# A change to a kernel

A Trainium2 kernel in raw Bass. Each change is traced through the code before it is run; then its result is given, and at the end why.

## The inputs

From the reference program:

~~~python
D_MODEL = 1024
BATCH = 1
SEQ = 256
DEPTH = 4
N_MIXERS = 3
HEAD_DIM = 64
N_HEADS = D_MODEL // HEAD_DIM
MIX_WIDTH = N_HEADS * HEAD_DIM
ROT_DIM = HEAD_DIM // 4
ROPE_THETA = 500000.0
Q_BLOCK = 128
IDX_HEADS = 8
IDX_DIM = 64
IDX_ROT = IDX_DIM // 4
TOPK_MAX = 256
DSA_BLOCK = 32
FOX_HEADS = N_HEADS
MLA_HEADS = N_HEADS
MLA_NOPE = 64
MLA_ROPE = 32
MLA_V = 64
Q_LORA = 384
KV_LORA = 256
D_FF = 2816
ALPHA = (2.0 * DEPTH) ** 0.25
BETA = (8.0 * DEPTH) ** -0.25
LN_EPS = 1e-5
RMS_EPS = 1e-6
N_DSA = (DEPTH + 2) // 3
N_FOX = (DEPTH + 1) // 3
N_MLA = DEPTH // 3
DSA_IN = 3 * MIX_WIDTH + IDX_HEADS * IDX_DIM + IDX_DIM + IDX_HEADS
FOX_IN = 3 * MIX_WIDTH + FOX_HEADS
MLA_IN = Q_LORA + KV_LORA + MLA_ROPE
DEPTH_2 = 1
ATTN_SCALE = HEAD_DIM ** -0.5
SWA_HEADS = 8
SWA_KV_HEADS = 2
SWA_WINDOW = 128
SWA_Q = SWA_HEADS * HEAD_DIM
SWA_KV = SWA_KV_HEADS * HEAD_DIM
SSM_WIDTH = 512
SSM_GROUP = 16
SSM_GROUPS = SSM_WIDTH // SSM_GROUP
SSM_STATE = 64
DT_MIN = 0.001
def setup_inputs(seed=0):
    out = dict(first_inputs(seed))
    for name, value in second_inputs(seed + 1).items():
        if name != "x":
            out[name + "_2"] = value
    return out
def setup_inputs(seed=0):
    import zlib
    import numpy as np
    out = dict(_drawn_inputs(seed))
    spreads = {}
    factors = {'mla_q_norm_g': 8.0,
     'mla_kv_norm_g': 8.0,
     'norm_mix_2': 5.933,
     'sinks_2': 44.072,
     'lam_re_2': 64.0,
     'lam_im_2': 37.856,
     'log_step_2': 39.736,
     'b_re_2': 54.056,
     'b_im_2': 53.712,
     'c_re_2': 54.224,
     'c_im_2': 53.064,
     'norm_ffn_2': 8.699,
     'norm_final_2': 7.992}
    for name, (base, spread) in spreads.items():
        noise = np.random.default_rng([zlib.crc32(name.encode()), seed]).standard_normal(out[name].shape)
        drawn = base * np.exp(spread * noise) if base else spread * noise
        out[name] = __import__('jax').numpy.asarray(drawn.astype(out[name].dtype))
    for name, factor in factors.items():
        out[name] = (out[name] * factor).astype(out[name].dtype)
    return out
~~~

## The kernel

This version passes the check below. Parts that the changes do not touch are left out, as marked.

~~~python
from contextlib import ExitStack
import numpy as np
import concourse.bass as bass
from concourse import mybir
F32 = mybir.dt.float32
F32R = mybir.dt.float32r
ALU = mybir.AluOpType
ACT = mybir.ActivationFunctionType
AX_X = mybir.AxisListType.X
P = 128
S = 256
NT = S // P
DM = 1024
KT = DM // P
DEPTH = 4
NH = 16
DH = 64
# ... lines 18 to 20 left out
QL, KVL, RP = 384, 256, 32
MD = DH + RP
# ... lines 23 to 31 left out
MLA_IN = QL + KVL + RP
# ... lines 33 to 41 left out
def tables():
    q = np.arange(P)[:, None]
    ident = np.eye(P, dtype=np.float32)
# ... lines 45 to 83 left out
def stages_plan():
    plan = [dict(kind="init", c=2 * ALPHA)]
    for layer in range(DEPTH):
        mix = ("dsa", "fox", "mla", "dsa")[layer]
# ... lines 88 to 117 left out
    for n, st in enumerate(plan):
# ... lines 119 to 144 left out
    slot, before, nth, ahead = [], [], [], []
# ... lines 146 to 160 left out
        self.eng, self.sem, self.n = eng, sem, 0
# ... lines 162 to 169 left out
def build(nc, a, out, plan, n_units):
    T = tables()
    with ExitStack() as ctx:
# ... lines 173 to 175 left out
        def sem(name):
            if name not in sems:
                sems[name] = ctx.enter_context(nc.semaphore(name))
            return sems[name]
# ... lines 180 to 185 left out
        xT = sb("xT", [P, KT, S])
        xh = sb("xh", [P, KT, S], F32R)
        xl = sb("xl", [P, KT, S], F32R)
# ... lines 189 to 191 left out
        xn = sb("xn", [P, NT, DM])
# ... lines 193 to 197 left out
        qkT = sb("qkT", [P, 4, 4 * P])
# ... lines 199 to 206 left out
        cum = sb("cum", [P, S], F32R)
        pick = sb("pick", [P, NH], F32R)
        bias = sb("bias", [P, 3 * P])
        acc = sb("acc", [P, 3 * P])
        ident = sb("ident", [P, P])
# ... lines 212 to 218 left out
        gains = sb("gains", [P, P])
# ... lines 220 to 227 left out
        rstd = sb("rstd", [P, NT, 2])
# ... lines 229 to 241 left out
        kr = sb("kr", [P, NT, RP])
        zf = gt[:, 0, 0:3 * NT * NH].rearrange("p (n t h) -> p n t h", n=3, t=NT)
        m8z = gt[:, 1, 0:3 * NT * NH].rearrange("p (n t h) -> p n t h", n=3, t=NT)
        ps = ctx.enter_context(nc.psum_tensor("ps", [P, 8, 512], F32))
        y = ps[:, 0:4, :].rearrange("p (t n) c -> p t n c", t=NT)
        def tb(st, t, k):
# ... lines 248 to 254 stand in the diff
            return t[:, :, :].rearrange("p a b -> p (a b)")[:, 0:512].rearrange("p (r s) -> p r s", r=2)
        def bc(ap, axis, shape):
            return ap.unsqueeze(axis).broadcast_to(shape)
# ... lines 258 to 265 left out
        def turns_at(st, i):
            if st["mix"] == "mla":
# ... lines 268 to 271 left out
        def turn_nth(st, i):
            if st["mix"] == "mla":
                return i + max(i - 1, 0)
            return i // 2 + max(2 * (i // 2) - 1, 0)
# ... lines 276 to 278 left out
        def qk_slot(st, i, k=0):
            return 2 * (i % 2) + k if st["mix"] == "mla" else i % 4
# ... lines 281 to 317 left out
        def split_hi(act, v):
            for u in range(split_to["hi"], min(v + 1, n_units)):
                w = widths[u]
                act.wait_ge(sem(f"loaded{slot[u]}"), 16 * nth[u])
                act.activation(hi(u)[:, 0:w], raw[:, (slot[u] + 1) % SLOTS, 0:w], ACT.Copy).then_inc(sem("hi_ready"), 1)
            split_to["hi"] = max(split_to["hi"], v + 1)
        def split_lo(dve, v):
            for u in range(split_to["lo"], min(v + 1, n_units)):
                w = widths[u]
                dve.wait_ge(sem("hi_ready"), u + 1)
                dve.tensor_tensor(lo(u)[:, 0:w], raw[:, (slot[u] + 1) % SLOTS, 0:w], hi(u)[:, 0:w].bitcast(F32),
                                  ALU.subtract).then_inc(sem("lo_ready"), 1)
            split_to["lo"] = max(split_to["lo"], v + 1)
        def unit_ready(pe, u):
            pe.wait_ge(sem("lo_ready"), u + 1)
# ... lines 333 to 408 left out
        slot, before, nth, ahead, sines_u = ring(plan, [src.shape[2] if len(src.shape) == 4 else 1 for src in units])
# ... lines 410 to 417 left out
        def attn_ahead(st, i):
            u, q = st["u"], i // 2
            if st["mix"] == "col":
                last = u + 3 + min(i, 2) if i < 3 else u + 5
            elif st["mix"] == "mla":
                last = u + 3 * q + 4 + i % 2
            else:
                last = unit_of(st, q + 1, 2) if i % 2 == 0 else unit_of(st, q + 2, 1)
            return min(last, st["end"]) + ahead[u]
# ... lines 427 to 430 left out
        def feature_major(pe, o, u, c0, kts, width, h=None, l=None):
# ... lines 432 to 436 left out
        def token_major(pe, o, u, c0, n, t, ks, width, k0=0, first=True, final=True, only=None):
            for i, k in enumerate(ks):
                if only is not None and i != only:
                    continue
                c = i * width + c0
                last = mm3(pe, o, xh[:, k0 + k, t * P:(t + 1) * P], xl[:, k0 + k, t * P:(t + 1) * P],
                           hi(u)[:, c:c + n], lo(u)[:, c:c + n], first and i == 0, final and i == len(ks) - 1)
            return last
        def down(pe, u, src, k0, t, c, ns=range(2)):
            for n in ns:
                c0 = c * DM + n * 512
# ... lines 448 to 455 left out
        def residual(pe, cx_ready, t, ks=range(KT)):
# ... lines 457 to 470 left out
            sp.dma_start(ident[:, :], nc.inline_tensor(T["ident"], name="ident_table").ap()).then_inc(sem("x_loaded"), 16)
# ... lines 472 to 506 left out
        def _(pool):
# ... lines 508 to 526 left out
            for st in plan:
# ... lines 528 to 530 left out
                if kind in ("norm", "final"):
                    for t in range(NT):
                        pool.wait_ge(sem("var_ready"), b("var_ready", 0) + t + 1)
                        pool.tensor_tensor(rstd[:, t, 0:1], ve[:, t, 0:1], mhalf[:, 0:1], ALU.pow).then_inc(sem("rstd_ready"), 1)
# ... lines 535 to 552 left out
                if kind == "ffn" and st["u"] == sines_u:
# ... lines 554 to 556 left out
                    A, Bk, C = (v.rearrange("p (j s) -> p j s", j=4) for v in (xn[:, 0, :], xn[:, 1, :], flat[:, 0:1024]))
# ... lines 558 to 585 left out
                if kind == "latent":
                    for t in range(NT):
                        pool.wait_ge(sem("la_var"), t + 1)
                        pool.tensor_tensor(rstd[:, t, :], ve[:, t, :], mhalf[:, :], ALU.pow).then_inc(sem("la_rstd"), 1)
                    pool.wait_ge(sem("la_kr"), 1)
                    rope(kr[:, :, :].unsqueeze(2), 0, RP // 2, rope_m, NT, 1, ropes)
                    pool.wait_ge(sem("rope_done"), ropes + 2)
                    for q in range(2):
                        ktm = tm(q)[:, NT * 4 * MD:].rearrange("p (t h d) -> p t h d", t=NT, h=4)
                        pool.tensor_copy(ktm[:, :, :, DH:MD], bc(kr[:, :, :], 2, [P, NT, 4, RP])).then_inc(sem("la_krope"), 1)
                if kind == "attn":
# ... lines 597 to 604 left out
                    def scale(g):
# ... lines 606 to 608 left out
                        pool.tensor_tensor(pr[:, h, P:], pr[:, h, P:], rs[:, h, 1:2].broadcast_to([P, S]), ALU.mult).then_inc(sem("p_ready"), 1)
# ... lines 610 to 616 left out
        def _(act):
# ... lines 618 to 620 left out
            def steps(part):
# ... lines 622 to 624 left out
                if part == 1:
# ... lines 626 to 631 left out
                    act.activation(prm[:, CO, :], prm[:, T0, :], ACT.Sin, scale=-1.0, bias=halfpi[:, :]).then_inc(sem("prm_act"), 1)
            for st in plan:
                kind, B, u = st["kind"], st["base"], st["u"]
                b = B.get
                def normal(t):
                    act.wait_ge(sem("nmr_ready"), b("nmr_ready", 0) + t + 1)
                    act.activation(xn[:, t, 0:512], y[:, t, 0, :], ACT.Identity, bias=nmr[:, t:t + 1],
                                   scale=rstd[:, t, 0:1]).then_inc(sem("xn_act"), 1)
                def turned(t):
                    tok = slice(t * P, (t + 1) * P)
                    for h in range(2):
# ... lines 643 to 656 left out
                        act.activation(xh[:, 4 * h:4 * h + 4, tok], xT[:, 4 * h:4 * h + 4, tok], ACT.Copy).then_inc(sem("xh_ready"), 1)
                    if st.get("keep"):
                        act.wait_ge(sem("xn_dve"), b("xn_dve") + t + 1)
                        act.activation(x2[:, t, :], y[:, t, :, :].rearrange("p n c -> p (n c)"), ACT.Copy).then_inc(sem("kept"), 1)
# ... lines 661 to 677 left out
                if kind == "ffn":
                    A, D = ffn_units(u)
                    for i in range(FIT):
# ... lines 681 to 684 left out
                        for t in range(NT):
                            if t == 0:
                                act.wait_ge(sem("h0_done"), b("h0_done", 0) + i + 1)
                            else:
                                act.wait_ge(sem("unit_used"), A(i) + 2)
# ... lines 690 to 698 left out
                        act.activation(oh[:, c:c + 2, :], ps[:, 6, :].rearrange("p (c s) -> p c s", c=2), ACT.Copy).then_inc(sem("gh_ready"), 1)
                    split_hi(act, D(FIT - 2) + ahead[u])
                if kind == "index":
                    n = st["j"]
                    for t in range(NT):
# ... lines 704 to 708 left out
                        act.activation(by_half(t), ps[:, t, :].rearrange("p (m c) -> p m c", m=2), ACT.Copy).then_inc(sem("ix_moved"), 1)
                    split_hi(act, u + 2 + ahead[u])
                    act.wait_ge(sem("ix_t"), 3 * n + 3)
                    act.activation(qkT[:, 1, :], ps[:, 6, :], ACT.Copy).then_inc(sem("ix_q1"), 1)
                    split_hi(act, u + 3 + ahead[u])
                    for h in range(8):
# ... lines 715 to 717 left out
                        act.activation(pr[:, h % 2, :], ps[:, 3 + h % 2, 0:3 * P], ACT.Relu, scale=0.125).then_inc(sem("ix_relu"), 1)
                if kind == "forget":
                    for t in range(NT):
                        split_hi(act, u + t + ahead[u])
                        act.wait_ge(sem("unit_used"), u + 2)
                        act.activation(halves(0, t), ps[:, t, :].rearrange("p (m c) -> p m c", m=2), ACT.Copy).then_inc(sem("qk_moved"), 1)
                    split_hi(act, u + 2 + ahead[u])
                    act.wait_ge(sem("fg_z"), 1)
                    act.activation(m8z[:, 0], zf[:, 0], ACT.Abs).then_inc(sem("fg_a"), 1)
                    act.wait_ge(sem("fg_a"), 1)
                    act.activation(m8z[:, 1], m8z[:, 0], ACT.Exp, scale=-1.0).then_inc(sem("fg_a"), 1)
# ... lines 729 to 737 stand in the diff
                    sc = (D ** -0.5)
                    def copies(q):
                        act.wait_ge(sem("unit_used"), unit_of(st, q, 1) + 1)
                        for t in range(NT):
                            act.activation(halves(q, t), ps[:, t, :].rearrange("p (m c) -> p m c", m=2), ACT.Copy).then_inc(sem("qk_moved"), 1)
                    def keys(q):
                        act.wait_ge(sem("unit_used"), unit_of(st, q, 2) + 1)
                        src = ps[:, 2, :].rearrange("p (t g d) -> p t g d", t=NT, g=4)[:, :, 0:2, :]
                        for n in range(2):
                            act.activation(kd(q)[:, :, :, n, :], src, ACT.Copy).then_inc(sem("qk_moved"), 1)
                    def latents(q, j):
                        act.wait_ge(sem("unit_used"), unit_of(st, q, j) + 1)
                        if j == 0:
                            o = tm(q)[:, 0:NT * 4 * MD].rearrange("p (t c) -> p t c", t=NT)
                            act.activation(o, ps[:, 0:2, 0:384], ACT.Copy).then_inc(sem("qk_moved"), 1)
                        else:
                            o = tm(q)[:, NT * 4 * MD:].rearrange("p (t h d) -> p t h d", t=NT, h=4)
                            src = ps[:, 2, :].rearrange("p (t h d) -> p t h d", t=NT, h=2)[:, :, :, 0:DH]
                            act.activation(o[:, :, 2 * j - 2:2 * j, 0:DH], src, ACT.Copy).then_inc(sem("qk_moved"), 1)
                    def turned_qk(i):
                        act.wait_ge(sem("x_filled1"), b("x_filled1", 0) + turn_nth(st, i) + 1)
                        n = MD if mla else P
                        act.activation(qkT[0:n, qk_slot(st, i, 1 if mla else 0), :], ps[0:n, 6, :], ACT.Copy).then_inc(sem("x_moved1"), 1)
                    def exps(g):
# ... lines 762 to 765 left out
                        act.activation(pr[:, h, 0:P], s_sb[:, h, 0:P], ACT.Exp, bias=nb[:, h, 0:1],
                                       scale=sc, accum_out=sm[:, h, 0:1])
                        act.activation(pr[:, h, P:], s_sb[:, h, P:], ACT.Exp, bias=nb[:, h, 1:2],
                                       scale=sc, accum_out=sm[:, h, 1:2]).then_inc(sem("exp_done"), 1)
                    def turned_p(i):
                        act.wait_ge(sem("x_filled1"), b("x_filled1", 0) + pturn_nth(st, i) + 1)
                        act.activation(pT[:, 1, :], ps[:, 6, 0:3 * P], ACT.Copy).then_inc(sem("x_moved1"), 1)
                    def outp(i):
                        act.wait_ge(sem("av_done"), b("av_done", 0) + 2 * i + 2)
                        act.activation(oh[:, i, :], ps[:, 7, 0:S], ACT.Copy).then_inc(sem("oh_ready"), 1)
# ... lines 776 to 782 left out
                    else:
# ... lines 784 to 790 left out
                        if not col:
                            split_hi(act, unit_of(st, 2, 0))
                    exps(0)
                    exps(1)
                    if not mla:
                        split_hi(act, u + 4 if col else unit_of(st, 2, 1))
                    for i in range(NP):
# ... lines 798 to 803 left out
                            keys(1)
                        for n in turns_at(st, i):
                            if mla or n % 2:
                                turned_qk(n)
# ... lines 808 to 820 stand in the diff
                    for m in range(2):
                        act.wait_ge(sem("unit_used"), u + m + 1)
                        act.activation(qk_tm[:, 512 * m:512 * m + 512], ps[:, m, :], ACT.Copy).then_inc(sem("u_moved"), 1)
                        split_hi(act, u + m + ahead[u])
                    act.wait_ge(sem("angles"), 1)
                    for m, o in enumerate((xn[:, :, :].rearrange("p t c -> p (t c)"), xT[:, :, :].rearrange("p k s -> p (k s)"))):
# ... lines 827 to 829 left out
                        act.activation(o, o, ACT.Sin, scale=-1.0, bias=halfpi[:, :]).then_inc(sem("trig"), 1)
                    act.activation(sines[:, :], sines[:, :], ACT.Sin).then_inc(sem("trig"), 1)
                if kind == "ssm":
# ... lines 833 to 839 left out
                    def gelu(q):
# ... lines 841 to 845 left out
                        act.activation(bh[:, q, :], acc[:, 0:S], ACT.Copy).then_inc(sem("gel_hi"), 1)
# ... lines 847 to 851 left out
                if kind == "glu":
# ... lines 853 to 856 left out
                    for m in range(2):
                        act.wait_ge(sem("glu_made"), m + 1)
                        act.activation(bh[:, 2 * m:2 * m + 2, :], qkT[:, m, :].rearrange("p (k s) -> p k s", k=2), ACT.Copy).then_inc(sem("glu_hi"), 1)
                if kind == "branches":
# ... lines 861 to 868 left out
                    for m in range(4):
# ... lines 870 to 872 left out
                        act.activation(xh[:, 2 * m:2 * m + 2, :], xT[:, 2 * m:2 * m + 2, :], ACT.Copy).then_inc(sem("mix_hi"), 1)
                if kind == "ff":
# ... lines 875 to 877 left out
                    def high(i, j, k0):
# ... lines 879 to 881 left out
                        act.activation(oh[:, 2 * j:2 * j + 2, :], xT[:, 2 * j:2 * j + 2, :], ACT.Copy).then_inc(sem("fh_ready"), 1)
# ... lines 883 to 893 left out
        def _(dve):
# ... lines 895 to 899 left out
            def steps(part):
# ... lines 901 to 912 left out
                if part == 2:
# ... lines 914 to 926 left out
                    tt(R_(PHL), R_(PHR), R_(PHH), ALU.subtract).then_inc(sem("prm_ready"), 1)
# ... lines 928 to 949 left out
            for st in plan:
                kind, B, u = st["kind"], st["base"], st["u"]
                b = B.get
                def stats(t):
# ... lines 954 to 965 left out
                    dve.scalar_tensor_tensor(out=nmr[:, t:t + 1], in0=mv[:, t, 0:1], scalar=0.0 if "rms" in st else -1.0,
                                             in1=rstd[:, t, 0:1], op0=ALU.mult, op1=ALU.mult).then_inc(sem("nmr_ready"), 1)
# ... lines 968 to 970 left out
                def turned(t):
                    tok = slice(t * P, (t + 1) * P)
# ... lines 973 to 984 left out
                    for h in range(2):
                        dve.wait_ge(sem("xh_ready"), b("xh_ready", 0) + 2 * t + h + 1)
                        dve.tensor_tensor(xl[:, 4 * h:4 * h + 4, tok], xT[:, 4 * h:4 * h + 4, tok],
                                          xh[:, 4 * h:4 * h + 4, tok].bitcast(F32), ALU.subtract).then_inc(sem("xl_ready"), 1)
# ... lines 989 to 1002 left out
                if kind == "final":
                    dve.wait_ge(sem("gain_in"), 16)
                    for t in range(NT):
# ... lines 1006 to 1008 left out
                        dve.tensor_tensor(xn[:, t, :], xn[:, t, :], sines[:, 0:DM], ALU.mult).then_inc(sem("out_ready"), 1)
                if kind == "ffn":
                    A, D = ffn_units(u)
                    for i in range(FIT):
# ... lines 1013 to 1023 left out
                        dve.tensor_tensor(ol[:, c:c + 2, :], ps[:, 6, :].rearrange("p (c s) -> p c s", c=2),
                                          oh[:, c:c + 2, :].bitcast(F32), ALU.subtract).then_inc(sem("gl_ready"), 1)
# ... lines 1026 to 1028 left out
                if kind == "index":
# ... lines 1030 to 1043 left out
                    dve.tensor_copy(qkT[:, 0, :], ps[:, 5, :]).then_inc(sem("ix_k"), 1)
# ... lines 1045 to 1068 left out
                if kind == "forget":
                    for m in range(2):
                        split_lo(dve, u + m + ahead[u])
# ... lines 1072 to 1076 left out
                    split_lo(dve, u + 2 + ahead[u])
                    ch.wait()
                    dve.wait_ge(sem("fg_l"), 1)
                    dve.tensor_tensor(zf[:, 2], zf[:, 1], m8z[:, 2], ALU.subtract).then_inc(sem("fg_lf"), 1)
                    dve.wait_ge(sem("fg_cum"), 1)
# ... lines 1082 to 1089 stand in the diff
                        else:
                            dve.wait_ge(sem("unit_used"), u + 3)
                        for n, w in enumerate((QL, KVL)):
                            ch.link(dve.bn_stats(st6[:, t, n, :], ps[:, 2 * t + n, 0:w]))
                        ch.wait()
                        for n in range(2):
                            ch.link(dve.bn_aggr(mv[:, n, :], st6[:, t, n, :]))
                        ch.wait()
                        ch.link(dve.tensor_tensor(ve[:, t, :], mv[:, :, 0], mv[:, :, 0], ALU.mult))
                        ch.wait()
# ... lines 1100 to 1118 stand in the diff
                    def turned_qk(i):
                        dve.wait_ge(sem("x_filled0"), b("x_filled0", 0) + turn_nth(st, i) + 1)
                        n = MD if mla else P
                        dve.tensor_copy(qkT[0:n, qk_slot(st, i), :], ps[0:n, 5, :]).then_inc(sem("x_moved0"), 1)
                    def mask_of(g):
                        if not col:
                            return bias if st["mix"] == "dsa" else causal
                        if g >= 2:
                            dve.wait_ge(sem("masked"), b("masked", 0) + g - 1)
# ... lines 1128 to 1133 left out
                    def front(g):
                        h = g % 2
                        mask = mask_of(g)
                        dve.wait_ge(sem("s_filled"), b("s_filled", 0) + g + 1)
# ... lines 1138 to 1143 left out
                        last.then_inc(sem("masked"), 1)
                        dve.wait_ge(sem("masked"), b("masked", 0) + g + 1)
# ... lines 1146 to 1161 left out
                    def low(i):
                        dve.wait_ge(sem("oh_ready"), b("oh_ready", 0) + i + 1)
                        dve.tensor_tensor(ol[:, i, :], ps[:, 7, 0:S], oh[:, i, :].bitcast(F32), ALU.subtract).then_inc(sem("ol_ready"), 1)
# ... lines 1165 to 1188 left out
                    else:
                        split_lo(dve, u + 2 if col else unit_of(st, 1, 0))
                        turned_qk(0)
                        if not col:
                            split_lo(dve, unit_of(st, 1, 1))
                    front(0)
                    front(1)
                    if not mla:
                        split_lo(dve, u + 3 if col else unit_of(st, 1, 2))
                        values(0)
                        split_lo(dve, u + 4 if col else unit_of(st, 2, 0))
                    for i in range(NP):
# ... lines 1201 to 1203 left out
                        for n in turns_at(st, i):
                            if mla or n % 2 == 0:
                                turned_qk(n)
                        if i + 1 < NP:
# ... lines 1208 to 1213 stand in the diff
                            values(1)
# ... lines 1215 to 1221 stand in the diff
                    for m in range(2):
                        split_lo(dve, u + m + ahead[u])
                if kind == "ssm":
                    ch.step(dve.memset(flat[:, :], 0.0))
# ... lines 1226 to 1228 left out
                    def build_z(q):
                        if q:
                            dve.wait_ge(sem("bt_turned"), q)
                        for r in range(2):
                            for half in range(2):
                                for j, o in enumerate(shifted(Z, r, half)):
                                    last = dve.tensor_copy(o, bb[half * 64:half * 64 + 64, r, 4 * q + j, :])
                        last.then_inc(sem("z_built"), 1)
                    def build_cl(q):
# ... lines 1238 to 1240 left out
                        for r in range(2):
                            for half in range(2):
                                for j, o in enumerate(shifted(CL, r, half)):
                                    c0 = r * P + 32 * j + 16 * half
# ... lines 1245 to 1252 left out
                    def glow(q):
                        dve.wait_ge(sem("gel_hi"), q + 1)
                        dve.tensor_tensor(bl[:, q, :], acc[:, 0:S], bh[:, q, :].bitcast(F32), ALU.subtract).then_inc(sem("gel_lo"), 1)
# ... lines 1256 to 1259 left out
                    for n in range(16):
# ... lines 1261 to 1267 left out
                        dve.tensor_tensor(wv[:, 1, :], ta[:, 1, :], tb2[:, 0, :], ALU.subtract).then_inc(sem("w_made"), 1)
# ... lines 1269 to 1284 left out
                if kind == "glu":
                    for m in range(2):
                        dve.wait_ge(sem("glu_sig"), m + 1)
                        sv = (sg, gt)[m][:, :, :].rearrange("p a s -> p (a s)")
                        dve.tensor_tensor(qkT[:, m, :], sv, ps[:, m, :], ALU.mult).then_inc(sem("glu_made"), 1)
                    for m in range(2):
                        dve.wait_ge(sem("glu_hi"), m + 1)
                        dve.tensor_tensor(bl[:, 2 * m:2 * m + 2, :], qkT[:, m, :].rearrange("p (k s) -> p k s", k=2),
                                          bh[:, 2 * m:2 * m + 2, :].bitcast(F32), ALU.subtract).then_inc(sem("glu_lo"), 1)
                if kind == "branches":
                    tmp = rt[:, :, :].rearrange("p a c -> p (a c)")
                    for J in range(2):
                        for m in range(3):
                            split_lo(dve, u + 9 * J + m + ahead[u])
                        for g in range(6 * J, 6 * J + 6):
                            jj, m = (g % 6) // 3, g % 3
                            mix = xT[:, 4 * J + 2 * jj:4 * J + 2 * jj + 2, :].rearrange("p k s -> p (k s)")
# ... lines 1302 to 1305 left out
                            dve.tensor_tensor(mix if m == 0 else tmp, sv, ps[:, 2 * m + jj, :], ALU.mult).then_inc(sem("gate_used"), 1)
# ... lines 1307 to 1315 left out
                    for m in range(4):
                        dve.wait_ge(sem("mix_hi"), m + 1)
                        dve.tensor_tensor(xl[:, 2 * m:2 * m + 2, :], xT[:, 2 * m:2 * m + 2, :],
                                          xh[:, 2 * m:2 * m + 2, :].bitcast(F32), ALU.subtract).then_inc(sem("mix_lo"), 1)
                if kind == "ff":
                    def square(j, k0):
                        dve.wait_ge(sem("relu_done"), k0 + 1)
                        r = flat[:, 512 * j:512 * j + 512].rearrange("p (k s) -> p k s", k=2)
                        dve.tensor_tensor(xT[:, 2 * j:2 * j + 2, :], r, r, ALU.mult).then_inc(sem("sq_done"), 1)
                    def low(j, k0):
                        dve.wait_ge(sem("fh_ready"), k0 + 1)
                        dve.tensor_tensor(ol[:, 2 * j:2 * j + 2, :], xT[:, 2 * j:2 * j + 2, :],
                                          oh[:, 2 * j:2 * j + 2, :].bitcast(F32), ALU.subtract).then_inc(sem("fl_ready"), 1)
# ... lines 1329 to 1338 left out
        def _(pe):
# ... lines 1340 to 1357 left out
            for st in plan:
                kind, B, u, prev = st["kind"], st["base"], st["u"], st["prev"]
                b = B.get
                def x_ready(t, h):
                    pe.wait_ge(sem("xl_ready"), b("xl_ready") - 3 + 2 * t + h)
                if kind == "ffn":
                    A, D = ffn_units(u)
# ... lines 1365 to 1396 left out
                    for i in range(1, FIT):
# ... lines 1398 to 1411 left out
                        if u == 0 and i == 2:
# ... lines 1413 to 1416 left out
                            pe.transpose(ps[:, 7, 128:256], brow[:, :], ident[:, :]).then_inc(sem("g_t"), 1)
# ... lines 1418 to 1433 left out
                if kind == "index":
# ... lines 1435 to 1447 left out
                    for t in range(NT):
                        last = token_major(pe, ps[:, 2, t * 72:t * 72 + 72], u + 2, 0, 72, t, range(KT), 72)
                    used(last)
                if kind == "forget":
                    for t in range(NT):
                        for m in range(2):
                            x_ready(t, m)
                            unit_ready(pe, u + m)
                            last = token_major(pe, ps[:, t, :], u + m, 0, 512, t, range(4), 512, k0=4 * m, first=m == 0, final=m == 1)
                            if t:
                                used(last)
                            elif m == 0:
                                turn_norm(prev, 1)
                    unit_ready(pe, u + 2)
                    for t in range(NT):
# ... lines 1463 to 1487 stand in the diff
                    D = MD if mla else DH
                    last_q = NG - 1
                    op = st["next"]["u"]
                    tms = [tm(q)[:, 0:2 * NT * 4 * D].rearrange("p (a t h d) -> p a t h d", a=2, t=NT, h=4) for q in range(NG)]
                    def wide(q, j, t):
                        v = unit_of(st, q, j)
                        if t == 0:
                            unit_ready(pe, v)
                            if q and j == 0:
                                pe.wait_ge(sem("qk_moved"), b("qk_moved", 0) + (4 if col else 2 * q))
                        last = token_major(pe, ps[:, t, :], v, 0, 512, t, range(4), 512, k0=4 * j, first=j == 0, final=j == 1)
                        if t:
                            used(last)
                    def narrow(q, t, ks=range(KT)):
# ... lines 1502 to 1529 left out
                    def bank_free(k, nth):
                        if nth:
                            pe.wait_ge(sem(f"x_moved{k}"), b(f"x_moved{k}", 0) + nth)
                    def turn(i):
# ... lines 1534 to 1542 left out
                        for k in range(2 if mla else 1):
                            bank = turn_bank(st, i, k)
                            bank_free(bank, turn_nth(st, i))
                            for n, (aq, t) in enumerate(((0, 0), (0, 1), (1, 0), (1, 1))):
                                o = ps[0:MD if mla else P, 5 + bank, n * P:(n + 1) * P]
# ... lines 1548 to 1552 left out
                                elif col:
                                    src = kd(q // 2)[:, t, q % 2, :, :].rearrange("p n d -> p (n d)")
                                else:
                                    src = tms[q][:, aq, t, 2 * m:2 * m + 2, :].rearrange("p h d -> p (h d)")
# ... lines 1557 to 1578 stand in the diff
                            pe.wait_ge(sem("p_ready"), b("p_ready", 0) + 2 * i + h + 1)
                            for n in range(3):
                                last = pe.transpose(ps[:, 5 + h, n * P:(n + 1) * P], pr[:, h, n * P:(n + 1) * P], ident[:, :])
                            last.then_inc(sem(f"x_filled{h}"), 1)
                    def values(i):
# ... lines 1584 to 1588 left out
                        for h in range(2):
                            pe.wait_ge(sem(f"x_moved{h}"), b(f"x_moved{h}", 0) + pturn_nth(st, i) + 1)
                            o = ps[DH * h:DH * h + DH, 7, 0:S]
# ... lines 1592 to 1600 left out
                    if col:
                        for t in range(NT):
                            for j in range(2):
                                x_ready(t, j)
                                unit_ready(pe, u + j)
                                last = token_major(pe, ps[:, t, :], u + j, 0, 512, t, range(4), 512, k0=4 * j, first=j == 0, final=j == 1)
# ... lines 1607 to 1610 left out
                        narrow(0, 0)
                        narrow(0, 1)
                        turn(0)
                        turn(1)
# ... lines 1615 to 1620 stand in the diff
                        pe.wait_ge(sem("la_krope"), 2)
                        latent_q(1, 0)
                        latent_q(1, 1)
                        turn(0)
                        scores(0)
                    else:
                        if st["mix"] == "dsa":
# ... lines 1628 to 1633 left out
                            for t in range(NT):
                                last = pe.transpose(ps[:, 7, t * P:(t + 1) * P], kid[:, t, :], ident[:, :])
# ... lines 1636 to 1643 left out
                            for h in range(8):
                                t, k = h // 4, h % 4
                                last = token_major(pe, ps[:, t, :], unit_of(st, 0, 1), 0, 512, t, range(4), 512, k0=4, first=False,
                                                   final=True, only=k)
# ... lines 1648 to 1892 left out
                if kind == "ff":
# ... lines 1894 to 1906 left out
                    for t in range(NT):
                        for n in range(2):
                            pe.matmul(y[:, t, n, :], ident[:, :], x2[:, t, n * 512:(n + 1) * 512], start=True, stop=False,
                                      skip_group_check=True)
# ... lines 1911 to 1950 left out
~~~

## The check

Each version is built for the chip and then run in the instruction-level simulator with its race detector on. The run must end, and the outputs must be finite and agree with the reference within bounds. A version can fail by a data race, a semaphore race, a deadlock, NaN or inf, wrong values, a read of memory that it has not written, or a refusal by the build. The simulator fills memory that was never written with NaN and refuses most reads of bytes that still belong to an earlier tile.

## Change 1, to the kernel above

~~~diff
--- before.py
+++ after.py
@@ -248,7 +248,9 @@
             first = 1 if t and st["next"]["kind"] == "ffn" else 4
             bank = (first, 5, 6, 7)[k // 2]
             return ps[:, bank, (k % 2) * P:(k % 2 + 1) * P]
-        G = {"qn": 112, "kvn": 115}
+        def latent_bank(t, k):
+            bank = ((5, 6), (7, 4))[t][k // 3]
+            return ps[:, bank, (k % 3) * P:(k % 3 + 1) * P]
         def by_half(t):
             return qk_tm[:, 0:1024].rearrange("p (m t c) -> p t m c", m=2, t=NT)[:, t]
         def s_flat(t):
@@ -729,9 +731,19 @@
                     act.wait_ge(sem("fg_a"), 2)
                     act.activation(m8z[:, 2], m8z[:, 1], ACT.Ln, bias=1.0).then_inc(sem("fg_l"), 1)
                 if kind == "latent":
-                    split_hi(act, u + 2 + ahead[u])
-                    act.wait_ge(sem("la_c"), 5)
-                    act.activation(xh[:, 0:5, :], xT[:, 0:5, :], ACT.Copy).then_inc(sem("la_ch"), 1)
+                    split_hi(act, u + ahead[u])
+                    for t in range(NT):
+                        tok = slice(t * P, (t + 1) * P)
+                        act.wait_ge(sem("la_rstd"), t + 1)
+                        act.activation(xn[:, t, QL:QL + KVL], ps[:, 2 * t + 1, 0:KVL], ACT.Identity, scale=rstd[:, t, 1:2]).then_inc(sem("la_cn"), 1)
+                        act.wait_ge(sem("la_t"), 2 * t + 2)
+                        for k in (3, 4):
+                            last = act.activation(xT[:, k, tok], latent_bank(t, k), ACT.Identity, scale=gains[:, 112 + k:113 + k])
+                        last.then_inc(sem("la_c"), 1)
+                        act.wait_ge(sem("la_c"), 2 * t + 2)
+                        act.activation(xh[:, 0:5, tok], xT[:, 0:5, tok], ACT.Copy).then_inc(sem("la_ch"), 1)
+                        if t == 0:
+                            split_hi(act, u + 1 + ahead[u])
                 if kind == "attn":
                     mla, col = st["mix"] == "mla", st["mix"] == "col"
                     D = MD if mla else DH
@@ -808,13 +820,13 @@
                         if mla and q + 1 < NG:
                             latents(q + 1, 1 + i % 2)
                         turned_p(i)
+                        split_hi(act, attn_ahead(st, i))
                         if i + 1 < NP:
                             exps(2 * i + 2)
                             exps(2 * i + 3)
                         if mla and i % 2 and q + 2 < NG:
                             latents(q + 2, 0)
                         outp(i)
-                        split_hi(act, attn_ahead(st, i))
                 if kind in ("oproj", "oproj2"):
                     split_hi(act, u + 2 + ahead[u])
                 if kind == "ssm_in":
@@ -1082,8 +1094,7 @@
                     ch.step(dve.tensor_copy(cum[0:16, :], ps[0:16, 7, 0:S]))
                     dve.tensor_tensor(cum[32:48, :], ps[0:16, 7, 0:S], cum[0:16, :].bitcast(F32), ALU.subtract).then_inc(sem("fg_sel"), 1)
                 if kind == "latent":
-                    for m in range(3):
-                        split_lo(dve, u + m + ahead[u])
+                    split_lo(dve, u - 1 + ahead[u])
                     def var(t):
                         if t == 0:
                             dve.wait_ge(sem("la_x0"), 1)
@@ -1100,19 +1111,26 @@
                         ch.link(dve.tensor_tensor(ve[:, t, :], ve[:, t, :], mv[:, :, 1], ALU.add))
                         ch.wait()
                         dve.tensor_scalar(ve[:, t, :], ve[:, t, :], RMS_EPS, None, ALU.add).then_inc(sem("la_var"), 1)
+                    def scaled(t):
+                        dve.wait_ge(sem("la_rstd"), t + 1)
+                        dve.tensor_scalar(xn[:, t, 0:QL], ps[:, 2 * t, 0:QL], rstd[:, t, 0:1], None, ALU.mult).then_inc(sem("la_cn"), 1)
+                    def moved(t):
+                        tok = slice(t * P, (t + 1) * P)
+                        dve.wait_ge(sem("la_t"), 2 * t + 1)
+                        for k in range(3):
+                            last = dve.tensor_scalar(xT[:, k, tok], latent_bank(t, k), gains[:, 112 + k:113 + k], None, ALU.mult)
+                        last.then_inc(sem("la_c"), 1)
+                        dve.wait_ge(sem("la_ch"), t + 1)
+                        dve.tensor_tensor(xl[:, 0:5, tok], xT[:, 0:5, tok], xh[:, 0:5, tok].bitcast(F32), ALU.subtract).then_inc(sem("la_cl"), 1)
                     var(0)
+                    scaled(0)
+                    split_lo(dve, u + ahead[u])
+                    moved(0)
                     var(1)
                     dve.tensor_copy(kr[:, :, :], ps[:, 1:4:2, 256:288]).then_inc(sem("la_kr"), 1)
-                    for t in range(NT):
-                        dve.wait_ge(sem("la_rstd"), t + 1)
-                        dve.tensor_scalar(xn[:, t, 0:QL], ps[:, 2 * t, 0:QL], rstd[:, t, 0:1], None, ALU.mult)
-                        dve.tensor_scalar(xn[:, t, QL:QL + KVL], ps[:, 2 * t + 1, 0:KVL], rstd[:, t, 1:2], None, ALU.mult).then_inc(sem("la_cn"), 1)
-                    dve.wait_ge(sem("la_t"), 1)
-                    for k in range(5):
-                        dve.tensor_scalar(xT[:, k, :], ps[:, 5 + k // 2, (k % 2) * S:(k % 2 + 1) * S],
-                                          gains[:, 112 + k:113 + k], None, ALU.mult).then_inc(sem("la_c"), 1)
-                    dve.wait_ge(sem("la_ch"), 1)
-                    dve.tensor_tensor(xl[:, 0:5, :], xT[:, 0:5, :], xh[:, 0:5, :].bitcast(F32), ALU.subtract).then_inc(sem("la_cl"), 1)
+                    scaled(1)
+                    split_lo(dve, u + 1 + ahead[u])
+                    moved(1)
                 if kind == "attn":
                     mla, col = st["mix"] == "mla", st["mix"] == "col"
                     D = MD if mla else DH
@@ -1208,6 +1226,7 @@
                             front(2 * i + 2)
                             front(2 * i + 3)
                         turned_p(i)
+                        split_lo(dve, attn_ahead(st, i))
                         if mla and q + 1 < NG:
                             latent_values(q + 1, 1 + i % 2)
                         if col and i == 2:
@@ -1215,7 +1234,6 @@
                         if not mla and not col and i % 2 == 0 and q + 1 < NG:
                             values(q + 1)
                         low(i)
-                        split_lo(dve, attn_ahead(st, i))
                 if kind in ("oproj", "oproj2"):
                     split_lo(dve, u + 2 + ahead[u])
                 if kind in ("ssm_in", "glu"):
@@ -1463,25 +1481,31 @@
                         last = token_major(pe, ps[:, 3, t * 16:t * 16 + 16], u + 2, 0, 16, t, range(KT), 16)
                     used(last)
                 if kind == "latent":
+                    def latents(t, m, ks):
+                        x_ready(t, int(m > 0))
+                        unit_ready(pe, u + m)
+                        for n, (c0, w) in enumerate(((0, QL), (QL, KVL + RP))):
+                            last = token_major(pe, ps[:, 2 * t + n, 0:w], u + m, c0, w, t, range(len(ks)), MLA_IN,
+                                               k0=ks[0], first=m == 0, final=m == 2)
+                        return last
+                    def turn_latents(t):
+                        pe.wait_ge(sem("la_cn"), 2 * t + 2)
+                        for k in range(5):
+                            last = pe.transpose(latent_bank(t, k), xn[:, t, k * P:(k + 1) * P], ident[:, :])
+                            if k in (2, 4):
+                                last.then_inc(sem("la_t"), 1)
+                    parts = list(enumerate((range(0, 3), range(3, 6), range(6, 8))))
                     for t in range(NT):
-                        for m, ks in enumerate((range(0, 3), range(3, 6), range(6, 8))):
-                            x_ready(t, int(m > 0))
-                            unit_ready(pe, u + m)
-                            for n, (c0, w) in enumerate(((0, QL), (QL, KVL + RP))):
-                                last = token_major(pe, ps[:, 2 * t + n, 0:w], u + m, c0, w, t, range(len(ks)), MLA_IN,
-                                                   k0=ks[0], first=m == 0, final=m == 2)
+                        for m, ks in parts:
+                            last = latents(t, m, ks)
                             if t:
                                 used(last)
                             elif m == 2:
                                 last.then_inc(sem("la_x0"), 1)
                             elif m == 0:
                                 turn_norm(prev, 1)
-                    pe.wait_ge(sem("la_cn"), 2)
-                    for k in range(5):
-                        for t in range(NT):
-                            last = pe.transpose(ps[:, 5 + k // 2, (k % 2) * S + t * P:][:, 0:P],
-                                                xn[:, t, k * P:(k + 1) * P], ident[:, :])
-                    last.then_inc(sem("la_t"), 1)
+                            if t and m == 1:
+                                turn_latents(0)
                     pe.wait_ge(sem("la_cl"), 1)
                 if kind == "attn":
                     mla, col = st["mix"] == "mla", st["mix"] == "col"
@@ -1557,22 +1581,36 @@
                                 last = pe.transpose(o, src, ident[:, :])
                             last.then_inc(sem(f"x_filled{bank}"), 1)
                     def scores(i):
-                        for h in range(2):
-                            g = 2 * i + h
+                        fox = st["mix"] == "fox"
+                        spans = ((0, P, 0, P), (P, 3 * P, P, S))
+                        def dots(h, c0, c1, q0, q1):
+                            A = qkT[0:MD, qk_slot(st, i, h), :] if mla else qkT[DH * h:DH * h + DH, qk_slot(st, i), :]
+                            return pe.matmul(ps[:, 3 + h, c0:c1], A[:, q0:q1], A[:, S:S + c1 - c0], start=True, stop=not fox,
+                                             skip_group_check=fox)
+                        if i and not mla:
+                            pe.wait_ge(sem("masked"), b("masked", 0) + 2 * i)
+                        for h in range(2 if mla else 1):
                             bank = turn_bank(st, i, h)
-                            if mla or h == 0:
-                                pe.wait_ge(sem(f"x_moved{bank}"), b(f"x_moved{bank}", 0) + turn_nth(st, i) + 1)
-                            A = qkT[0:MD, qk_slot(st, i, h), :] if mla else qkT[DH * h:DH * h + DH, qk_slot(st, i), :]
-                            if g >= 2:
-                                pe.wait_ge(sem("masked"), b("masked", 0) + g - 1)
-                            o = ps[:, 3 + h, :]
-                            fox = st["mix"] == "fox"
-                            for c0, c1, qa, ka in ((0, P, A[:, 0:P], A[:, S:S + P]), (P, 3 * P, A[:, P:S], A[:, S:])):
-                                last = pe.matmul(o[:, c0:c1], qa, ka, start=True, stop=not fox)
-                                if fox:
-                                    row = pick[:, g:g + 1].broadcast_to([P, P])
-                                    last = pe.matmul(o[:, c0:c1], row, cum[:, 0:c1 - c0], start=False, stop=True)
-                            last.then_inc(sem("s_filled"), 1)
+                            pe.wait_ge(sem(f"x_moved{bank}"), b(f"x_moved{bank}", 0) + turn_nth(st, i) + 1)
+                            if mla:
+                                if i:
+                                    pe.wait_ge(sem("masked"), b("masked", 0) + 2 * i + h - 1)
+                                for span in spans:
+                                    last = dots(h, *span)
+                                last.then_inc(sem("s_filled"), 1)
+                        if not mla:
+                            for span in spans:
+                                for h in range(2):
+                                    last = dots(h, *span)
+                                    if not fox and span[0]:
+                                        last.then_inc(sem("s_filled"), 1)
+                        if fox:
+                            for h in range(2):
+                                row = pick[:, 2 * i + h:2 * i + h + 1].broadcast_to([P, P])
+                                for c0, c1, q0, q1 in spans:
+                                    last = pe.matmul(ps[:, 3 + h, c0:c1], row, cum[:, 0:c1 - c0], start=False, stop=True,
+                                                     skip_group_check=True)
+                                last.then_inc(sem("s_filled"), 1)
                     def pturn(i):
                         for h in range(2):
                             bank_free(h, pturn_nth(st, i))
@@ -1615,6 +1653,12 @@
                         scores(0)
                     elif mla:
                         latent_q(0, 0)
+                        pe.wait_ge(sem("la_cn"), 4)
+                        for k in range(5):
+                            last = pe.transpose(latent_bank(1, k), xn[:, 1, k * P:(k + 1) * P], ident[:, :])
+                            if k in (2, 4):
+                                last.then_inc(sem("la_t"), 1)
+                        pe.wait_ge(sem("la_cl"), 2)
                         latent_q(0, 1)
                         latent_kv(0, 1)
                         latent_kv(0, 2)
~~~

### Trace

1. Hunks, in order.
 - Helper `G` goes; `latent_bank(t, k)` gives banks 5/6 for t=0 and 7/4 for t=1, 128 columns per k.
 - ACT latent: per-token `xn[:, t, 384:640]` from bank 2t+1, `xT` k=3,4, `xh`; semaphores `la_cn`, `la_c`, `la_ch`.
 - ACT and DVE attn: the `split_hi`/`split_lo` of `attn_ahead` move earlier in the loop.
 - DVE latent: `scaled(t)` and `moved(t)` per token, with different splits.
 - PE latent: `turn_latents(0)` goes between m=1 and m=2 of t=1.
 - PE `scores`: rewritten, spans outside heads, with `skip_group_check`.
 - PE attn mla: the t=1 transposes follow `latent_q(0, 0)`.

2. `G` had the entries 112 and 115; the new code uses `112 + k`, with k=3 giving 115, as the old loop did. The largest bank slice is (2)*128 to 384 of 512 columns, so it is in bounds. Transposes and reads are F32 in both.

3. Latent counts, t=0. PE raises `la_x0` after m=2, DVE runs `var(0)`, Pool raises `la_rstd` to 1, then DVE `scaled(0)` and ACT each raise `la_cn`, giving 2. PE waits `2 * t + 2` = 2, then raises `la_t` at k=2 and k=4. DVE waits 1, ACT waits 2. Each raises `la_c`; ACT waits 2, raises `la_ch`; DVE waits 1 and raises `la_cl`.
 Could a t=1 increment stand in for a t=0 one? DVE `scaled(1)` comes after `moved(0)`, which waits `la_t` ≥ 1 and so follows PE's `la_cn` ≥ 2. DVE's second `la_c` follows `la_ch` ≥ 1, which follows `la_c` ≥ 2. Every count is met by one set of increments. For t=1 the values are 4, 3/4, 4, 2, 2, in the same shape.

4. Do the transposes overwrite unread banks? `turn_norm(prev, 1)` uses banks 4 to 7 through `tb`. `latents(1, 1)` first executes `x_ready(1, 1)`, which waits for the last `xl_ready` of that norm, made from `xT` after those banks were read. Banks 5 and 6 are free at `turn_latents(0)`, and 7 and 4 later.

5. Overwritten operands. `xh[:, 0:5, 0:128]` is rewritten after `la_t` ≥ 2, later on PE than every t=0 latent matmul. For tokens 128 to 255, ACT waits `la_t` ≥ 4, issued after m=2 of t=1; the Trainium skill's TensorE page says matmuls complete in program order. `latent_q(0, 0)` follows `la_cl` ≥ 1; if it writes bank 0, as the copy `ps[:, 0:2, 0:384]` indicates, that bank was read by `scaled(0)`, already done.

6. Bank sharing between ACT and DVE. In `moved(t)` DVE reads bank 5 (or 7) and ACT reads 6 (or 4), apart. But DVE's `kr` copy reads `ps[:, 1:4:2, 256:288]`, banks 1 and 3, right after `var(1)`, while ACT's t=1 activation reads bank 3 after `la_rstd` ≥ 2, which needs only `la_var` = 2. No printed wait orders the two reads. They are reads of disjoint columns; on silicon an overlap would collide. In time, `kr` is issued straight after `var(1)`, while ACT waits for a Pool operation and two semaphore hops, so an overlap is possible rather than certain. This stays as a lesser suspicion.

7. Splits in latent. PE raises `unit_used` for m=0 and m=1 of t=1 before `turn_latents(0)` waits. If unit u+m+ahead needs unit u+m used, as the `ssm_in` lines indicate, ACT's u+ahead and u+1+ahead can both load with no cycle. `split_lo(dve, u - 1 + ahead[u])` must cover u+2 before `la_x0`; `ring` and the value of `ahead` are left out, so this is undecided.

8. Splits in attn. For mla, `last = u + 3 * q + 4 + i % 2` is `unit_of(q+1, 1 + i % 2)`, whose use ACT has just waited for in `latents(q + 1, 1 + i % 2)`. For dsa, fox and col the PE loop is left out, so the moved wait cannot be placed against it.

9. `scores` waits. For i=1 not mla, PE waits `masked` ≥ 2, raised by `front(0)` and `front(1)`, which need `s_filled` 1 and 2 from `scores(0)`. For mla the threshold is 2i+h-1 = g-1, as before. `s_filled` rises twice per i in every branch, h=0 first: dsa on span 1, fox after its row matmuls. No cycle arises here.

10. `scores` data, fox, i=0. Each `dots` has `start=True` and, for fox, `stop=False`. The issue order is:
 - h=0, columns 0:128 of bank 3, start;
 - h=1, columns 0:128 of bank 4, start;
 - h=0, columns 128:384 of bank 3, start;
 - h=1, columns 128:384 of bank 4, start;
 - then row matmuls with `start=False` on 0:128 and 128:384 of each bank.
 Does the second start in bank 3 harm the first group? The Trainium skill's PSUM page states that such a matmul clears the written bits of the whole 2 KiB bank on the quadrants it writes, not only its own columns. All four quadrants are written (M = 128). After the third matmul the bits of columns 0:128 are clear and those of 128:384 set, with data intact.
 The row matmul on 0:128 therefore finds clear bits and overwrites: q·k is lost and only the `cum` row remains. On 128:384 the bits are set, so it adds correctly.

11. Did the removed code avoid this? It issued start on 0:128, added the row there, and only then started 128:384, so the first group was complete before its bits were cleared. `skip_group_check=fox` also switches off the group check that might have objected. `dsa` and mla have no later `start=False` matmul, so cleared bits do them no harm.

12. Effect: for every fox head and every i, the first 128 queries get scores made of the forget row alone, plus mask and bias. The softmax stays finite but its weights ignore q and k. Nothing unwritten is read, so no NaN follows. Half of the tokens of the fox layer are wrong, and the two later layers carry this on.

13. Ranking. The lost q·k product in fox occurs on every schedule and no semaphore is involved. The bank 3 read pair of step 6 depends on timing or on how strictly reads are judged, and the unseen splits carry no evidence of a cycle. The forecast is finite wrong values from the fox layer.

Verdict before the run: it gives wrong values (chance of passing: 14 in 100).

### Result

The version failed with a data race.

~~~text
PsumBankConflict: PSUM bank conflict (core 0): Activation READ(ps) and the earlier DVE READ(ps) both use PSUM bank 3, partitions 0-31, and nothing orders them: the earlier instruction is DVE instruction #944 and engine Activation is only synchronized with DVE instructions through #943.
Prior Instruction I-6429 : DVE TensorCopy out=[dt.float32@kr_set:[[64, 128], [1, 64]]] in=[dt.float32@ps_set+768:[[4096, 128], [1024, 2], [1, 32]]]  update:S[la_kr]++1
Current Instruction I-3291 : ACT Activation wait:S[la_rstd]>=2 out=[dt.float32@xn_set+1408:[[2048, 128], [1, 256]]] in=[dt.float32@ps_set+1536:[[4096, 128], [1, 256]], 0, dt.float32@rstd_set+3:[[4, 128], [1, 1]], 0] func=ActivationFunctionType.Identity  update:S[la_cn]++1
~~~

## Trying a fix

Step 6 found this: the `kr` copy (I-6429) and ACT's token-1 activation (I-3291, `la_rstd` ≥ 2) both read bank 3; ACT is synchronized through #943, the copy is #944. ACT must await `la_kr`. Step 10's fox bit-clearing fault is mended too, restoring row matmuls before each later start.

~~~diff
--- before.py
+++ after.py
@@ -736,4 +736,6 @@
                         tok = slice(t * P, (t + 1) * P)
                         act.wait_ge(sem("la_rstd"), t + 1)
+                        if t:
+                            act.wait_ge(sem("la_kr"), 1)
                         act.activation(xn[:, t, QL:QL + KVL], ps[:, 2 * t + 1, 0:KVL], ACT.Identity, scale=rstd[:, t, 1:2]).then_inc(sem("la_cn"), 1)
                         act.wait_ge(sem("la_t"), 2 * t + 2)
@@ -1605,11 +1607,12 @@
                                     if not fox and span[0]:
                                         last.then_inc(sem("s_filled"), 1)
-                        if fox:
-                            for h in range(2):
-                                row = pick[:, 2 * i + h:2 * i + h + 1].broadcast_to([P, P])
-                                for c0, c1, q0, q1 in spans:
-                                    last = pe.matmul(ps[:, 3 + h, c0:c1], row, cum[:, 0:c1 - c0], start=False, stop=True,
-                                                     skip_group_check=True)
-                                last.then_inc(sem("s_filled"), 1)
+                                if fox:
+                                    c0, c1 = span[0:2]
+                                    for h in range(2):
+                                        row = pick[:, 2 * i + h:2 * i + h + 1].broadcast_to([P, P])
+                                        last = pe.matmul(ps[:, 3 + h, c0:c1], row, cum[:, 0:c1 - c0], start=False, stop=True,
+                                                         skip_group_check=True)
+                                        if c0:
+                                            last.then_inc(sem("s_filled"), 1)
                     def pturn(i):
                         for h in range(2):
~~~

`la_kr` is raised once, by the copy itself, and DVE reaches it after `var(1)` without needing ACT's token-1 work, so the wait orders the reads and closes no cycle. In fox each 0:128 group now ends before the next start clears its bank, and `s_filled` still rises twice per call, head 0 first. The moved splits and `split_lo(dve, u - 1 + ahead[u])` rest on left-out lines and remain the chief risk. Chance of passing: 77 in 100.

The patched version passed the check.

The run confirms that the patched version orders the two reads, and it passes, though it was not run on a chip. The `la_kr` wait cures the fault and gives up only the overlap of ACT's token-1 activation with the `kr` copy. The fox hunk gives up issuing both spans' q·k products before the rows; no run tested it alone, so its need rests on the printed lines and the PSUM page, not on a run. The risk forecast for the splits, which rests on left-out lines, did not show.

## Why change 1 failed

The rule comes from the check's message and from the Trainium skill's PSUM page: two engines must be kept apart by bank and 32-partition quadrant, reads against reads included, whatever the columns.

Before the change, DVE made both reads, so no second engine read bank 3 in this stage.

On a chip, the same page reports wrong data and an error when such reads overlap. Whether these two would overlap was not run.

The trace in hindsight. Step 13 went wrong. Step 6 had found the exact pair and written "No printed wait orders the two reads", then called an overlap "possible rather than certain" and the pair "a lesser suspicion". The check's race detector looks for a missing order, so the conflict needed no timing luck. Step 13 also put wrong values first, although they show only when the outputs are compared, after a run that the detector stops.

Step 10's fox fault follows from the printed lines and the PSUM page, but its wrong values were not confirmed: the failing run stopped at the conflict, and the patched version already has the fox rows moved. There each bank's row matmul on 0:128 comes before the start on 128:384, so it still finds its bits set and adds.

To carry over. When a change moves a PSUM read from one engine to another, list every other engine's access to that bank and quadrant, reads included, and for each pair find what orders it, such as a wait on a semaphore raised by the earlier access itself or by a later compute instruction of the same engine. A missing order is a fault under this check even where the timing makes an overlap unlikely.
